# A change to a kernel

A Trainium2 kernel in Tile. Each change is traced through the code before it is run; then its result is given, and at the end why.

## The inputs

From the reference program:

~~~python
D_MODEL = 1024
BATCH = 1
SEQ = 1024
DEPTH = 1
DEC_BATCH = 8
DEC_SEQ = 1
PAST_LEN = 1024
PAGE_SIZE = 128
H_RET = 4
DK_RET = D_MODEL // 8
DV_RET = D_MODEL // 8
RET_WIDTH = H_RET * DV_RET
H_DIFF = 4
DH_DIFF = D_MODEL // 16
DV_DIFF = 2 * DH_DIFF
DIFF_WIDTH = H_DIFF * DV_DIFF
MIX_WIDTH = RET_WIDTH + DIFF_WIDTH
IN_SPLITS = (H_RET * DK_RET, H_RET * DK_RET, H_RET * DV_RET, RET_WIDTH,
             H_DIFF * 2 * DH_DIFF, H_DIFF * 2 * DH_DIFF, H_DIFF * DV_DIFF)
IN_WIDTH = sum(IN_SPLITS)
D_FF = ((8 * D_MODEL // 3 + 127) // 128) * 128
CONV_W = 3
RET_CHUNK = 128
Q_BLOCK = 128
EPS = 1e-6
NEG_INF = -1e30
kernel_name = "hybrid_retention_diffattn_convffn_step"
_drawn_inputs = setup_inputs
def setup_inputs(seed: int = 0) -> dict:
    key = jax.random.key(seed)
    ks = jax.random.split(key, 24)
    f32 = jnp.float32
    n_pages = PAST_LEN // PAGE_SIZE
    n_pool = (5 * DEC_BATCH * n_pages + 3) // 4
    nrm = lambda k, shape, s: jax.random.normal(k, shape, f32) * s
    perm = jax.random.permutation(ks[0], n_pool)[:DEC_BATCH * n_pages]
    return {
        'x_prompt': nrm(ks[1], (BATCH, SEQ, D_MODEL), 1.0),
        'x_sample': nrm(ks[2], (DEC_BATCH, DEC_SEQ, D_MODEL), 1.0),
        'state_ret': nrm(ks[3], (DEPTH, DEC_BATCH, H_RET, DK_RET, DV_RET), 0.5),
        'cache_k': nrm(ks[4], (DEPTH, n_pool, PAGE_SIZE, H_DIFF, 2, DH_DIFF), 1.0),
        'cache_v': nrm(ks[5], (DEPTH, n_pool, PAGE_SIZE, H_DIFF, DV_DIFF), 1.0),
        'state_conv': nrm(ks[6], (DEPTH, DEC_BATCH, CONV_W - 1, D_FF), 1.0),
        'page_table': perm.reshape(DEC_BATCH, n_pages).astype(jnp.int32),
        'norm_mix_pre': 1.0 + nrm(ks[7], (DEPTH, D_MODEL), 0.02),
        'norm_mix_post': 1.0 + nrm(ks[8], (DEPTH, D_MODEL), 0.02),
        'w_in': nrm(ks[9], (DEPTH, D_MODEL, IN_WIDTH), D_MODEL ** -0.5),
        'w_o': nrm(ks[10], (DEPTH, MIX_WIDTH, D_MODEL), MIX_WIDTH ** -0.5),
        'lambda_q1': nrm(ks[11], (DEPTH, DH_DIFF), 0.1),
        'lambda_k1': nrm(ks[12], (DEPTH, DH_DIFF), 0.1),
        'lambda_q2': nrm(ks[13], (DEPTH, DH_DIFF), 0.1),
        'lambda_k2': nrm(ks[14], (DEPTH, DH_DIFF), 0.1),
        'subln_g': 1.0 + nrm(ks[15], (DEPTH, DV_DIFF), 0.02),
        'norm_ffn_pre': 1.0 + nrm(ks[16], (DEPTH, D_MODEL), 0.02),
        'norm_ffn_post': 1.0 + nrm(ks[17], (DEPTH, D_MODEL), 0.02),
        'w_ffn_in': nrm(ks[18], (DEPTH, D_MODEL, 2 * D_FF), D_MODEL ** -0.5),
        'conv_w': nrm(ks[19], (DEPTH, CONV_W, D_FF), CONV_W ** -0.5),
        'conv_b': nrm(ks[20], (DEPTH, D_FF), 0.01),
        'w_ffn_out': nrm(ks[21], (DEPTH, D_FF, D_MODEL), D_FF ** -0.5),
    }
def setup_inputs(seed=0):
    import zlib
    import numpy as np
    out = dict(_drawn_inputs(seed))
    spreads = {}
    factors = {'norm_mix_post': 3.628,
     'subln_g': 4.24,
     'norm_ffn_pre': 2.974,
     'norm_ffn_post': 4.963,
     'conv_b': 8.0}
    for name, (base, spread) in spreads.items():
        noise = np.random.default_rng([zlib.crc32(name.encode()), seed]).standard_normal(out[name].shape)
        drawn = base * np.exp(spread * noise) if base else spread * noise
        out[name] = __import__('jax').numpy.asarray(drawn.astype(out[name].dtype))
    for name, factor in factors.items():
        out[name] = (out[name] * factor).astype(out[name].dtype)
    return out
~~~

## The kernel

This version passes the check below. Parts that the changes do not touch are left out, as marked.

~~~python
import math
from contextlib import ExitStack
import concourse.bass as bass
import concourse.tile as tile
from concourse import mybir
from concourse.bass import ds
from concourse._compat import with_exitstack
F32 = mybir.dt.float32
F32R = mybir.dt.float32r
I32 = mybir.dt.int32
AF = mybir.ActivationFunctionType
ALU = mybir.AluOpType
AX = mybir.AxisListType
PS = bass.MemoryType.PSUM
DR = bass.MemoryType.DRAM
P = 128
D = 1024
T = 1024
NS = 8
TT = T + NS
SEG = TT // 3
YN = 256
YS = (TT - YN) // 2
ND = D // P
DFF = 2816
NF = DFF // P
H = 4
NPAGE = 8
NPOOL = 80
EPS = 1e-6
LAM0 = 0.8 - 0.6 * math.exp(0.0)
RSC = 128.0 ** -0.5
C_ID, C_ONE, C_KD, C_EV, C_OD, C_M8, C_SEL, C_M2, C_NH = 0, 128, 256, 260, 261, 262, 270, 302, 430
C_W = 438
def col_blocks(n):
    return [(c, min(P, n - c)) for c in range(0, n, P)]
D_RATE, R_RATE, K_PACE, V_PACE = 1.42, 0.88, 3.0, 2.35
PG_BUFS, AHEAD, TAIL = 4, 2, 2
V_AHEAD, V_POOL = 3, (1,)
WARM = 11
@with_exitstack
def step_kernel(ctx: ExitStack, tc: tile.TileContext, gam, g128, xT, w_in, w_o, w_f, w_y, norms, ngb, cst, subln,
# ... lines 43 to 45 left out
    def opened(name, side="left"):
        cm = tc.tile_pool(name=name, bufs=1, side=side, reuse_waits="tile")
        return cm, cm.__enter__()
    def closed(*cms):
        for cm in cms:
            cm.__exit__(None, None, None)
    c_cm, cp = opened("consts")
    w_cm, wp = opened("weights")
    sp_cm, sp = opened("segs", "right")
    dp = ctx.enter_context(tc.tile_pool(name="spill", bufs=1, space=DR))
    qa = ctx.enter_context(tc.tile_pool(name="banks", bufs=1, space=PS))
    NB = {"mm": 2, "S": 3, "t": 2, "o": 1}
    def bank(tag, name):
        return qa.tile([P, 512], F32, tag=tag, bufs=NB[tag], name=name)
    def bank4(tag, name):
        return bank(tag, name).rearrange("p (a b) -> p a b", b=P)
    gn = cp.tile([P, 4, ND], F32, name="gn")
    nc.scalar.dma_start(gn, norms)
    ct = cp.tile([P, C_W], F32, name="ct")
    nc.scalar.dma_start(ct, cst)
    ident = ct[:, C_ID:C_ID + P]
    ones = ct[:, C_ONE:C_ONE + P]
    nh = ct[:, C_NH:C_NH + 8]
    ones_r = cp.tile([P, P], F32R, name="ones_r")
    nc.vector.tensor_copy(ones_r, ones)
    x1d = dp.tile([P, ND, TT], F32, name="x1d")
    md = [dp.tile([P, TT], F32, name=f"md{i}") for i in range(8)]
    warm = cp.tile([P, 1], F32, name="warm")
# ... lines 74 to 76 left out
    def load_w(src):
        raw = wp.tile([P, ND, P], F32, tag="wraw", bufs=2, name="wraw")
        raw_dmas.append(nc.sync.dma_start(raw, src).ins)
        return raw
    def split_w(raw, pl=None, tag="", parts=1, bufs=2):
        pl = pl or wp
        hi = pl.tile([P, ND, P], F32R, tag="wh" + tag, bufs=bufs, name="wh")
        lo = pl.tile([P, ND, P], F32R, tag="wl" + tag, bufs=bufs, name="wl")
        for i in range(parts):
            k = slice(i * ND // parts, (i + 1) * ND // parts)
            nc.scalar.activation(hi[:, k], raw[:, k], AF.Copy)
            nc.vector.tensor_tensor(lo[:, k], raw[:, k], hi[:, k].bitcast(F32), ALU.subtract)
        return hi, lo
    def prod3(ps, wh, wl, ah, al, order, n0, n1, first=True, last=True):
        for i, k in enumerate(order):
            nc.tensor.matmul(ps, lhsT=wh[:, k, :], rhs=ah[:, k, n0:n1], start=(first and i == 0), stop=False)
            nc.tensor.matmul(ps, lhsT=wh[:, k, :], rhs=al[:, k, n0:n1], start=False, stop=False)
            nc.tensor.matmul(ps, lhsT=wl[:, k, :], rhs=ah[:, k, n0:n1], start=False,
                             stop=(last and i == len(order) - 1))
    def rstd_1(pl, acc):
        n = acc.shape[1]
        blks = col_blocks(n)
        nb = len(blks)
        n1 = bank("t", "n1")[:, 0:nb]
        nc.vector.memset(n1[:, nb - 1:nb], 0.0)
        for b, (c, w) in enumerate(blks):
            nc.tensor.matmul(n1[0:w, b:b + 1], lhsT=acc[:, c:c + w], rhs=ones[:, 0:1], start=True, stop=True)
        ms = pl.tile([P, nb], F32, tag="ms", bufs=2, name="ms")
        nc.vector.tensor_scalar(ms, n1, 1.0 / D, EPS, ALU.mult, ALU.add)
        rr = pl.tile([P, nb], F32, tag="rr", bufs=2, name="rr")
        nc.gpsimd.tensor_tensor(rr, ms, nh[:, 0:nb], ALU.pow)
        rs = pl.tile([P, 2, nb], F32R, tag="rs", bufs=2, name="rs")
        nc.vector.tensor_copy(rs[:, 0, :], rr)
        nc.vector.tensor_tensor(rs[:, 1, :], rr, rs[:, 0, :].bitcast(F32), ALU.subtract)
        dg = pl.tile([P, 2, n], F32R, tag="dg", bufs=1, name="dg")
        for b, (c, w) in enumerate(blks):
            for i in range(2):
                nc.vector.tensor_scalar(dg[:, i, c:c + w], ident[:, 0:w], rs[:, i, b:b + 1].bitcast(F32), None,
                                        ALU.mult)
        return dg
    def rstd_2(dg):
        n = dg.shape[2]
        bc = bank("t", "bc")[:, 0:n]
        for i in range(2):
            nc.tensor.matmul(bc, lhsT=ones_r, rhs=dg[:, i, :], start=(i == 0), stop=(i == 1))
        return bc
    def new_acc(pl, bufs=1, n=SEG):
        return pl.tile([P, n], F32, tag="acc", bufs=bufs, name="acc")
    def add_sq(pl, acc, src, first, eng, dve=False, bufs=3):
        if first:
            nc.scalar.activation(acc, src, AF.Square)
        else:
            sq = pl.tile([P, acc.shape[1]], F32, tag="sq", bufs=bufs, name="sq")
            if dve:
                nc.vector.tensor_tensor(sq, src, src, ALU.mult)
            else:
                nc.scalar.activation(sq, src, AF.Square)
            eng.tensor_tensor(acc, acc, sq, ALU.add)
    pa_cm, pa = opened("pa")
    px_cm, px = opened("px")
    wz = px.tile([P, 512], mybir.dt.bfloat16, name="wz")
    nc.vector.memset(wz, 0.0)
    wps = bank("t", "wps")
    for _ in range(WARM):
        nc.tensor.matmul(wps, lhsT=wz[:, 0:P], rhs=wz, start=True, stop=True)
    def aux(shape=None, name="aux", dt=F32):
        return pb.tile(shape or [P, TT], dt, tag="aux", bufs=8, name=name)
    rbc = pa.tile([P, TT], F32, name="rbc")
    raws = [wp.tile([P, ND, P], F32, tag="wraw", bufs=2, name="wraw") for _ in range(2)]
    raws.append(px.tile([P, ND, P], F32, name="wraw"))
    xraw = [px.tile([P, ND, SEG], F32, name=f"xraw{s}") for s in range(3)]
# ... lines 148 to 157 left out
    zs = pa.tile([P, 28, NS], F32, name="zs")
    nc.gpsimd.memset(zs, 0.0)
    xhl, accs = [], []
    def prep_x(s):
        a = sp.tile([P, ND, SEG + 2], F32R, tag="seg", bufs=6, name="xh")
        b = sp.tile([P, ND, SEG + 2], F32R, tag="seg", bufs=6, name="xl")
        for k in range(ND):
            nc.scalar.activation(a[:, k, 0:SEG], xraw[s][:, k, :], AF.Identity, scale=gn[:, 0, k:k + 1])
            nc.vector.scalar_tensor_tensor(b[:, k, 0:SEG], xraw[s][:, k, :], gn[:, 0, k:k + 1],
                                           a[:, k, 0:SEG].bitcast(F32), ALU.mult, ALU.subtract)
        xhl.append((a, b))
    def squares_x(s):
        acc = new_acc(px)
        for k in range(ND):
            add_sq(px, acc, xraw[s][:, k, :], k == 0, nc.gpsimd, dve=(k % 4 == 3))
        return acc
    def x_rstd(s, dg):
        bc = rstd_2(dg)
        nc.vector.tensor_copy(rbc[:, s * SEG:(s + 1) * SEG], bc)
    Z = {}
    seen = set()
    def z_unit(e, s, w, ps):
        prod3(ps, *w, *xhl[s], range(ND), 0, SEG)
    def z_evac(e, s, ps):
        scale = 0.125 if 16 <= e < 20 else (RSC if 4 <= e < 8 else 1.0)
        if e not in Z:
            Z[e] = pa.tile([P, TT], F32, tag="zT", bufs=8, name="z")
        seen.add((e, s))
        z = Z[e]
        sl = slice(s * SEG, (s + 1) * SEG)
        nc.vector.scalar_tensor_tensor(z[:, sl], ps, scale, rbc[:, sl], ALU.mult, ALU.mult)
        if 12 <= e < 16:
            nc.scalar.activation(z[:, sl], z[:, sl], AF.Silu)
        if s == 2:
            nc.gpsimd.tensor_copy(zs[:, e, :], z[:, T:TT])
            if 20 <= e < 24:
                nc.scalar.dma_start(kT[e - 20], z)
            if 24 <= e < 28:
                nc.scalar.dma_start(vT[e - 24], z)
# ... lines 197 to 199 left out
    for s in range(3):
# ... lines 201 to 204 left out
        if s == 0:
            for k in range(ND):
                for i in range(2):
                    prod3(units[i][2], *w3[i], *xhl[0], [k], 0, SEG, first=(k == 0), last=(k == ND - 1))
            z_unit(head[2], 0, w3[2], units[2][2])
            dg = rstd_1(px, squares_x(0))
        else:
            for i, (e, _, ps) in enumerate(units):
                z_unit(e, s, w3[i], ps)
                if i == 1:
                    x_rstd(s - 1, dg)
                    for p in pend:
                        z_evac(*p)
                    pend = []
            if s == 1:
                dg = rstd_1(px, squares_x(1))
        pend += units
    w_next = split_w(load_w(w_in[17]))
    raw_next = load_w(w_in[21])
    def x_last(dg):
        x_rstd(2, dg)
        for p in pend:
            z_evac(*p)
    LATE = {}
    def tail_a():
        nonlocal pb, pd, pk, msd, nlam, lcol, gs
        pb_cm, pb = opened("pb")
        pd_cm, pd = opened("pd")
        LATE["pk"], pk = opened("pk", "right")
        LATE.update(pb=pb_cm, pd=pd_cm)
        msd = pb.tile([P, 4, NS], F32, name="msd")
        lam_t = aux([P, 4, 64], name="lam_t")
        nc.scalar.dma_start(lam_t, lams)
        lsc = aux([P, 64], name="lsc")
        ld = pa.tile([P, 2], F32, name="ld")
        for i in range(2):
            nc.vector.tensor_tensor_reduce(lsc, lam_t[:, 2 * i, :], lam_t[:, 2 * i + 1, :], 1.0, 0.0,
                                           ALU.mult, ALU.add, ld[:, i:i + 1])
        le = pa.tile([P, 2], F32, name="le")
        nc.scalar.activation(le, ld, AF.Exp)
        nlam = pa.tile([P, 1], F32, name="nlam")
        nc.vector.scalar_tensor_tensor(nlam, le[:, 1:2], LAM0, le[:, 0:1], ALU.subtract, ALU.subtract)
        lcol = pa.tile([P, 1], F32, name="lcol")
        nc.vector.scalar_tensor_tensor(lcol, ct[:, C_OD:C_OD + 1], nlam, ct[:, C_EV:C_EV + 1],
                                       ALU.mult, ALU.add)
        gs = pa.tile([P, 1], F32, name="gs")
        nc.scalar.dma_start(gs, subln)
    pb = pd = pk = msd = nlam = lcol = gs = None
    def m_out(name):
        return pb.tile([P, TT], F32, tag="mt", bufs=1, name=name)
    def transpose4(src, evac):
        tp = bank4("t", "tp")
        for i, a in enumerate(src):
            nc.tensor.transpose(tp[:, i, :], a, ident)
        evac(tp[:, 0:len(src), :])
    def blocks(z, g):
        return [z[:, (4 * g + i) * P:(4 * g + i + 1) * P] for i in range(4)]
    def sub_norm(on, n, c=1.0):
        ss = pa.tile([P, n], F32, tag="ss", bufs=2, name="ss")
        for i in range(n):
            sq = pb.tile([P, P], F32, tag="sqn", bufs=2, name="sqn")
            nc.scalar.activation(sq, on[:, i, :], AF.Square, accum_out=ss[:, i:i + 1])
        nc.vector.tensor_scalar(ss, ss, 1.0 / (c * c * P), EPS / (c * c), ALU.mult, ALU.add)
        rr = pa.tile([P, n], F32, tag="rrn", bufs=2, name="rrn")
        nc.gpsimd.tensor_tensor(rr, ss, nh[:, 0:n], ALU.pow)
        nc.vector.tensor_tensor(on, on, rr.unsqueeze(2).broadcast_to([P, n, P]), ALU.mult)
    def diff_head(h):
        zq, zk, zv = Z.pop(16 + h), Z.pop(20 + h), Z.pop(24 + h)
        bias = aux([P, 1024], name="bias")
        nc.sync.dma_start(bias, alibi[h])
        lo_h, hi_h = slice(0, 64), slice(64, 128)
        ks = [pd.tile([P, 1024], F32R, name=f"ks{m}", tag=f"ks{m}") for m in range(2)]
        qs = [pd.tile([P, 1024], F32R, name=f"qs{m}", tag=f"qs{m}") for m in range(2)]
        kl = pd.tile([P, 1024], F32R, name="kl", tag="kl")
        ql = aux([P, 1024], name="ql", dt=F32R)
        nc.scalar.activation(qs[0], zq[:, 0:T], AF.Copy)
        nc.scalar.activation(ks[0], zk[:, 0:T], AF.Copy)
        nc.vector.tensor_tensor(ql, zq[:, 0:T], qs[0].bitcast(F32), ALU.subtract)
        nc.vector.tensor_tensor(kl, zk[:, 0:T], ks[0].bitcast(F32), ALU.subtract)
        nc.sync.dma_start(ks[1][lo_h].bitcast(F32), ks[0][hi_h].bitcast(F32))
        nc.sync.dma_start(ks[1][hi_h].bitcast(F32), ks[0][hi_h].bitcast(F32))
        nc.sync.dma_start(qs[1][hi_h].bitcast(F32), qs[0][hi_h].bitcast(F32))
        nc.sync.dma_start(qs[1][lo_h].bitcast(F32), ql[hi_h].bitcast(F32))
        nc.sync.dma_start(ks[0][hi_h].bitcast(F32), ks[0][lo_h].bitcast(F32))
        nc.sync.dma_start(qs[0][hi_h].bitcast(F32), ql[lo_h].bitcast(F32))
        vn = zv[:, 0:T].rearrange("p (a b) -> p a b", b=P)
        for g in range(2):
            transpose4(blocks(zv, g), lambda tp: nc.scalar.activation(vn[:, 4 * g:4 * g + 4, :], tp, AF.Copy))
        yield
        A = {}
        R0 = {}
        OP = {}
        def score(i, m, n0, w, pt, mn):
            r = slice(64 * m, 64 * m + 64)
            n1 = min(w, n0 + 512)
            sps = bank("S", "sps")[:, 0:n1 - n0]
            q = slice(i * P, (i + 1) * P)
            nc.tensor.matmul(sps, lhsT=qs[m][:, q], rhs=ks[m][:, n0:n1], start=True, stop=False)
            nc.tensor.matmul(sps, lhsT=qs[m][r, q], rhs=kl[r, n0:n1], start=False, stop=True)
            mo = pa.tile([P, 1], F32, tag="mn", bufs=6, name="mn")
            nc.vector.tensor_tensor_reduce(pt[:, n0:n1], sps, bias[:, 1024 - w + n0:1024 - w + n1],
                                           -1.0, mn, ALU.add, ALU.min, mo)
            return mo
        def tr(i):
            p0, p1 = A[i]
            for j0 in range(0, i + 1, 4):
                nj = min(4, i + 1 - j0)
                transpose4([p0[:, (j0 + j) * P:(j0 + j + 1) * P] for j in range(nj)],
                           lambda tp: nc.scalar.activation(
                               p1[:, j0 * P:(j0 + nj) * P].rearrange("p (a b) -> p a b", b=P), tp, AF.Copy))
        def av_mm(i):
            g, il = divmod(i, 4)
            if il == 0:
                OP[g] = bank4("o", "ops")
            _, at = A.pop(i)
            for j in range(i + 1):
                nc.tensor.matmul(OP[g][:, il, :], lhsT=at[:, j * P:(j + 1) * P], rhs=vn[:, j, :],
                                 start=(j == 0), stop=(j == i))
        def post1(g):
            on = pb.tile([P, 4, P], F32, tag="on", bufs=1, name="on")
            nc.vector.tensor_tensor(on, OP.pop(g), R0[g].unsqueeze(2).broadcast_to([P, 4, P]), ALU.mult)
            sub_norm(on, 4, 1.0 - LAM0)
            return on
        def post2(g, on):
            transpose4([on[:, i, :] for i in range(4)],
                       lambda tp: nc.scalar.activation(
                           mt[:, 512 * g:512 * g + 512].rearrange("p (a b) -> p a b", b=P), tp,
                           AF.Identity, scale=gs))
        on0 = None
        mt = m_out("mtd")
        for i in range(8):
            w = (i + 1) * P
            if i > 1:
                tr(i - 2)
            if i % 4 == 0:
                R0[i // 4] = pa.tile([P, 4], F32, tag="r0", bufs=2, name="r0")
            sm = pa.tile([P, 2], F32, tag="sm", bufs=4, name="sm")
            pm_ = []
            for m in range(2):
                pt = aux([P, 1024], name="pt")
                mn = score(i, m, 0, w, pt, 3e38)
                if m == 1 and i > 1:
                    av_mm(i - 2)
                    if i == 5:
                        on0 = post1(0)
                if w > 512:
                    mn = score(i, m, 512, w, pt, mn)
                nc.scalar.activation(pt[:, 0:w], pt[:, 0:w], AF.Exp, bias=mn, scale=-1.0,
                                     accum_out=sm[:, m:m + 1])
                pm_.append(pt)
            p0, p1 = pm_
            rs = pa.tile([P, 2], F32, tag="rs", bufs=4, name="rs")
            nc.vector.reciprocal(rs, sm)
            nc.vector.tensor_copy(R0[i // 4][:, i % 4:i % 4 + 1], rs[:, 0:1])
            cf = pa.tile([P, 1], F32, tag="cf", bufs=4, name="cf")
            nc.vector.scalar_tensor_tensor(cf, sm[:, 0:1], nlam, rs[:, 1:2], ALU.mult, ALU.mult)
            nc.vector.scalar_tensor_tensor(p0[:, 0:w], p1[:, 0:w], cf, p0[:, 0:w], ALU.mult, ALU.add)
            A[i] = (p0, p1)
            yield
            if i == 6:
                post2(0, on0)
        tr(6)
        av_mm(6)
        yield
        tr(7)
        av_mm(7)
        on1 = post1(1)
        yield
        yield
        post2(1, on1)
        nc.sync.dma_start(md[4 + h][:, 0:T], mt[:, 0:T])
        yield
    PR = {}
    def pr_tile(shape, name, dt=F32, **kw):
        return PR["pool"].tile(shape, dt, name=name, **kw)
    def sample_attention():
        ptt = pk.tile([1, NS * NPAGE], I32, name="ptt")
# ... lines 382 to 385 left out
        q8 = pk.tile([NS, 512], F32, tag="qb", bufs=2, name="q8")
        nc.scalar.activation(q8, q_ps[0:NS, :], AF.Copy)
        q8d = dp.tile([NS, 512], F32, name="q8d")
        nc.sync.dma_start(q8d, q8)
        sc = pk.tile([P, NPAGE, H, 32], F32, tag="sc", name="sc")
        nc.gpsimd.memset(sc, 0.0)
        pz = pk.tile([P, H, 32], F32, tag="s5", bufs=3, name="pz")
        nc.gpsimd.memset(pz, 0.0)
        vd = pk.tile([P, H, 32], F32, tag="s5", bufs=3, name="vd")
        nc.gpsimd.memset(vd, 0.0)
        ez = pk.tile([P, 40], F32, name="ez")
# ... lines 397 to 399 left out
        def page(i):
            src = kpool if i < NS * NPAGE else vpool
            i %= NS * NPAGE
            with ExitStack() as es:
                if not page_dmas:
                    es.enter_context(tc.issue_after(raw_dmas[6]))
                if len(page_dmas) >= 8:
                    es.enter_context(tc.issue_after(page_dmas[-8]))
                reg = nc.sync.value_load(ptt[0:1, i:i + 1], min_val=0, max_val=NPOOL - 1)
            pg = pk.tile([P, H, P], F32, name="pg", tag="pg", bufs=PG_BUFS)
            page_dmas.append(nc.sync.dma_start(pg, src[ds(reg, 1)].rearrange("a p h e -> (a p) h e")).ins)
            return pg
        def qrow(b):
            qb = pk.tile([P, 512], F32, tag="qb", bufs=2, name="qb")
            nc.sync.dma_start(qb, q8d[b:b + 1, :].broadcast_to([P, 512]))
            return qb
# ... lines 416 to 418 left out
        def get(ahead):
            while len(pages) < ahead + 1 and todo:
                pages.append(page(todo.pop(0)))
            return pages.pop(0)
        yield
        q_next = qrow(0)
        held = None
        def reduce_page(kp, b, p):
            nc.vector.tensor_reduce(sc[:, p, :, 2 * b:2 * b + 2], kp.rearrange("p h (m e) -> p h m e", m=2),
                                    AX.X, ALU.add)
# ... lines 429 to 445 left out
        ps = sc.rearrange("p a h c -> p (a h c)")
        mna = 3e38
        for g in range(2):
# ... lines 449 to 451 left out
            bis = pk.tile([P, 512], F32, tag="qb", bufs=2, name="bis")
            nc.sync.dma_start(bis, alibi_s[:, 512 * g:512 * g + 512])
            mo = pa.tile([P, 1], F32, tag="mn", bufs=6, name="mna")
# ... lines 455 to 461 left out
        sv = pk.tile([P, 8], F32, name="sv")
# ... lines 463 to 465 left out
        nc.scalar.activation(ps, ps, AF.Exp, bias=mns, scale=-1.0, accum_out=sma)
        nc.scalar.activation(pnw, snb, AF.Exp, bias=mns, scale=1.0)
# ... lines 468 to 471 left out
        selc = pk.tile([P, 32], F32, name="selc")
        nc.vector.tensor_scalar(selc, ct[:, C_SEL:C_SEL + 32], cfs, None, ALU.mult)
        dx = pk.tile([P, 128], F32, tag="s5", bufs=3, name="dx")
# ... lines 475 to 482 left out
        at = pk.tile([P, NPAGE, NS, H], F32, name="at")
# ... lines 484 to 487 left out
        vx = pk.tile([P, P], F32, tag="s5", bufs=3, name="vx")
# ... lines 489 to 491 left out
        on_s = pk.tile([P, 1, P], F32, tag="s5", bufs=3, name="on_s")
# ... lines 493 to 507 left out
        for b0 in range(0, NS, 2):
            accs_v = [pk.tile([P, H, P], F32, tag="qb", bufs=2, name="acc_v") for _ in range(2)]
# ... lines 510 to 539 left out
    def ret_head(h):
        zq, zk, zv = Z.pop(h), Z.pop(4 + h), Z.pop(8 + h)
# ... lines 542 to 548 left out
        for g in range(2):
            aps = bank4("S", "aps")
            for i in range(4):
                c = slice((4 * g + i) * P, (4 * g + i + 1) * P)
                nc.tensor.matmul(aps[:, i, :], lhsT=zk[:, c], rhs=zq[:, c], start=True, stop=True)
            nc.vector.tensor_tensor(att[:, 4 * g:4 * g + 4, :], aps, rd[:, 0:1, :].broadcast_to([P, 4, P]),
                                    ALU.mult)
        for g in range(2):
            transpose4(blocks(zv, g), lambda tp: nc.scalar.activation(vn[:, 4 * g:4 * g + 4, :], tp, AF.Copy))
        yield
        for g in range(2):
            transpose4(blocks(zk, g), lambda tp: nc.scalar.activation(
                kn[:, 4 * g:4 * g + 4, :], tp, AF.Identity, scale=ct[:, C_KD + h:C_KD + h + 1]))
        nc.gpsimd.tensor_tensor(qd, qd, rd[:, 1:2, :].broadcast_to([P, 8, P]), ALU.mult)
        yield
        st = aux([P, 8, P], name="st")
        for g in range(2):
# ... lines 566 to 569 left out
            for i in range(4):
# ... lines 571 to 573 left out
                else:
                    nc.vector.scalar_tensor_tensor(st[:, c, :], st[:, c - 1, :], g128[h], kvp[:, i, :],
                                                   ALU.mult, ALU.add)
        nc.scalar.dma_start(rsp[h], st[:, 7, :])
        qs, ks, vs = zs[:, h, :], zs[:, 4 + h, :], zs[:, 8 + h, :]
        q8 = PR["q8"]
        for j in range(2):
# ... lines 581 to 613 left out
        on = att
# ... lines 615 to 652 left out
    def sides():
        for h in range(H):
            while not all((e, 2) in seen for e in (16 + h, 20 + h, 24 + h)):
                yield
            yield from diff_head(h)
        closed(LATE["pd"])
        PR["cm"], PR["pool"] = opened("pr")
        PR["q8"] = pr_tile([P, NS, 32], "q8")
        nc.gpsimd.memset(PR["q8"], 0.0)
        for h in range(H):
            while not all((e, 2) in seen for e in (h, 4 + h, 8 + h)):
                yield
            yield from ret_head(h)
    def stage_m(s, ks):
        n = SEG if s < 2 or ks[0] < 4 else SEG - NS
        ms = PR["pool"].tile([P, 4, SEG], F32, tag="ms", bufs=2, name="ms")
        for i, k in enumerate(ks):
            nc.sync.dma_start(ms[:, i, 0:n], md[k][:, s * SEG:s * SEG + n])
        return ms
    side = sides()
    credit = pages_due = 0.0
    blocks_left = [17, 21, 25, 18, 19, 22, 26, 23, 27] + \
        [e for h in range(H) for e in (4 + h, h, 8 + h, 12 + h)]
    done = 3
    for n, e in enumerate(blocks_left):
# ... lines 678 to 683 left out
        for s in range(3):
            ps = bank(("mm", "mm", "S" if "pool" in PR else "mm")[s], "ps_in")[:, 0:SEG]
            z_unit(e, s, w, ps)
            if n == 0 and s == 0:
                dg = rstd_1(px, squares_x(2))
            if n == 0 and s == 1:
                x_last(dg)
                closed(px_cm)
                tail_a()
            z_evac(e, s, ps)
            if done >= 4:
                credit += D_RATE if e >= 16 else R_RATE
                while credit >= 1.0:
                    next(side, None)
                    credit -= 1.0
            if e == 19 and s == 2:
                PR["pager"] = sample_attention()
            if "pager" in PR:
                pages_due += V_PACE if "v" in PR else K_PACE
                while pages_due >= 1:
                    pages_due -= 1
                    if next(PR["pager"], 0) == 0:
                        del PR["pager"]
                        break
        done += 1
    order = [4, 5, 6, 7, 0, 1, 2, 3]
    mhl = [[sp.tile([P, ND, SEG + 2], F32R, tag="seg", bufs=6, name=n) for n in ("mh", "ml")] for _ in range(3)]
    def split_m(s, src, k0, nk, c0=0, n=SEG):
        a, b = mhl[s]
        o = (slice(None), slice(k0, k0 + nk), slice(c0, c0 + n))
        nc.scalar.activation(a[o], src, AF.Copy)
        nc.vector.tensor_tensor(b[o], src, a[o].bitcast(F32), ALU.subtract)
    def split_last(s):
        split_m(s, PR["last"][:, s * SEG:(s + 1) * SEG].unsqueeze(1), 3, 1)
    first = {}
# ... lines 719 to 750 left out
    def norms_stage(s, acc, mix):
        yield
        dg = rstd_1(pw, acc)
        yield
        yield
        bc = rstd_2(dg)
        x1 = pw.tile([P, ND, SEG], F32, tag="x1", name="x1")
# ... lines 758 to 768 left out
        yield
        dg = rstd_1(pw, acc2)
        yield
        yield
        bc = rstd_2(dg)
        a = sp.tile([P, ND, SEG + 2], F32R, tag="seg", bufs=6, name="hh")
        b = sp.tile([P, ND, SEG + 2], F32R, tag="seg", bufs=6, name="hl")
        if s == 0:
            zt = pw.tile([P, ND, 2], F32, name="zt")
# ... lines 778 to 783 left out
        for d in range(ND):
            t = pw.tile([P, SEG], F32, tag="sq", bufs=3, name="ht")
# ... lines 786 to 796 left out
    for s in range(3):
        mh, ml = mhl[s]
        acc = new_acc(pw, 2)
        mix = []
        for d in range(ND):
# ... lines 802 to 811 left out
            mx = pw.tile([P, SEG], F32, tag="mix", bufs=8, name="mix")
# ... lines 813 to 822 left out
    cwt = ft.tile([P, NF, 3], F32, name="cwt")
    nc.scalar.dma_start(cwt, cw)
    cbt = ft.tile([P, NF], F32, name="cbt")
    nc.scalar.dma_start(cbt, cb)
    sct = ft.tile([P, NF, NS, 2], F32, name="sct")
    nc.scalar.dma_start(sct, sconv)
    gsm = ft.tile([P, NF, NS], F32, name="gsm")
    usm = ft.tile([P, NF, NS], F32, name="usm")
    cpt = ft.tile([P, NF, 2], F32, name="cpt")
    def bank_f(name):
        nonlocal rot
        rot += 1
        return bank(("mm", "S", "S", "mm", "S", "o")[rot % 6], name)
    def ffn_in(j, s, wg, wu):
# ... lines 837 to 842 left out
        c = ft.tile([P, SEG], F32, tag="c", bufs=3, name="c")
# ... lines 844 to 854 left out
    def wpair(j):
        where = (ft, "2") if j % 2 else (None, "")
        return split_w(load_w(w_f[j]), *where), split_w(load_w(w_f[NF + j]), *where)
    def ffn_samples():
        sc1 = ft.tile([P, NF, NS], F32, name="sc1")
        sc2 = ft.tile([P, NF, NS], F32, name="sc2")
# ... lines 861 to 875 left out
    a01 = f1.tile([P, NF, 2 * SEG], F32, name="a01")
# ... lines 877 to 883 left out
    for _ in chain:
# ... lines 885 to 887 left out
    a2 = f2.tile([P, NF, SEG], F32, name="a2")
    av.append(a2)
    for _ in ffn_in(0, 2, *wj[0]):
        pass
    w_next = wpair(2)
    for _ in ffn_in(1, 2, *wj[1]):
# ... lines 894 to 904 left out
    py_cm, py = opened("py", "right")
    def finish(part, acc, fv, x1):
        dg = rstd_1(py, acc)
        yield
        bc = rstd_2(dg)
        bs = py.tile([P, YS], F32, tag="bs", name="bs")
        nc.scalar.activation(bs, bc, AF.Copy)
        yield
        for d in range(ND):
            nc.vector.tensor_tensor(fv[:, d, :], fv[:, d, :], bs, ALU.mult)
            nc.gpsimd.tensor_tensor(x1[:, d, :], x1[:, d, :], fv[:, d, :], ALU.add)
            nc.sync.dma_start(yT[part, :, d, :], x1[:, d, :])
            yield
    def split_y(raw, pl=None, bufs=2):
        pl = pl or wp
        wh = pl.tile([P, 2, 512], F32R, tag="wh", bufs=bufs, name="wyh")
        wl = pl.tile([P, 2, 512], F32R, tag="wl", bufs=bufs, name="wyl")
        nc.scalar.activation(wh, raw, AF.Copy)
        nc.vector.tensor_tensor(wl, raw, wh.bitcast(F32), ALU.subtract)
        return wh, wl
    def split_a(n, srcs):
        ah = py.tile([P, n], F32R, tag="ah", bufs=4, name="ah")
        al = py.tile([P, n], F32R, tag="al", bufs=4, name="al")
        c = 0
        for src in srcs:
            o = slice(c, c + src.shape[1])
            c += src.shape[1]
            nc.scalar.activation(ah[:, o], src, AF.Copy)
            nc.vector.tensor_tensor(al[:, o], src, ah[:, o].bitcast(F32), ALU.subtract)
        return ah, al
    def load_t(part, g, f):
        raw = wp.tile([P, 2, 512], F32, tag="wraw", bufs=2, name="wyraw")
        nc.sync.dma_start(raw, w_y[g, f // 2])
        src = lambda i: ([a01[:, i, 0:YS]] if part == 0 else [a01[:, i, YS:2 * SEG], a2[:, i, YN:SEG]])
        return (*split_y(raw), [split_a(YS, src(f + i)) for i in range(2)])
    def load_n(f):
        pl, bufs = (py, 1) if f % 3 == 1 else (wp, 2)
        raw = pl.tile([P, 2, 512], F32, tag="wraw", bufs=bufs, name="wyraw")
        nc.sync.dma_start(raw, w_y[:, f // 2, :, f % 2].rearrange("g p c -> p g c"))
        return (*split_y(raw, pl, bufs), split_a(YN, [a2[:, f, 0:YN]]))
    loads = iter([(load_t, (p, g, f)) for p in range(2) for g in range(2) for f in range(0, NF, 2)]
                 + [(load_n, (f,)) for f in range(NF)])
    def load_next():
        f, args = next(loads, (None, None))
        return f(*args) if f else None
    chain = None
    y_next = load_next()
    for part in range(2):
        x1 = py.tile([P, ND, YS], F32, tag="x1", bufs=2, name="x1y")
# ... lines 954 to 958 left out
        fv = py.tile([P, ND, YS], F32, tag="fv", bufs=2, name="fv")
        acc = new_acc(py, 2, YS)
        for g in range(2):
            pss = [bank(t, "ps_y")[:, 0:YS] for t in (("S", "S", "mm", "mm"), ("S", "o", "t", "mm"))[g]]
            def step(f, i, d, wh, wl, ah, al):
                w = slice(d * P, d * P + P)
                nc.tensor.matmul(pss[d], lhsT=wh[:, i, w], rhs=ah, start=(f == 0), stop=False)
                nc.tensor.matmul(pss[d], lhsT=wh[:, i, w], rhs=al, start=False, stop=False)
                nc.tensor.matmul(pss[d], lhsT=wl[:, i, w], rhs=ah, start=False, stop=(f == NF - 1))
# ... lines 968 to 990 left out
    gb = py.tile([P, D], F32, name="gb")
    nc.sync.dma_start(gb, ngb)
    xt = py.tile([P, ND, YN], F32, tag="x1", bufs=2, name="xt")
    nc.sync.dma_start(xt, x1d[:, :, 2 * SEG:2 * SEG + YN])
    xn = py.tile([P, 2, D], F32, tag="x1", bufs=2, name="xn")
    fn = py.tile([P, 2, D], F32, tag="fv", bufs=2, name="fn")
    sn = py.tile([P, 2, 4], F32, name="sn")
    psn = [[bank(t, "ps_n") for t in ts] for ts in (("S", "S"), ("mm", "o"))]
    def step_n(f, b, c, wh, wl, ah, al):
        t = slice(b * P, b * P + P)
        nc.tensor.matmul(psn[b][c], lhsT=ah[:, t], rhs=wh[:, c], start=(f == 0), stop=False)
        nc.tensor.matmul(psn[b][c], lhsT=ah[:, t], rhs=wl[:, c], start=False, stop=False)
        nc.tensor.matmul(psn[b][c], lhsT=al[:, t], rhs=wh[:, c], start=False, stop=(f == NF - 1))
# ... lines 1004 to 1006 left out
        wh, wl, a = y_next.pop(0)
# ... lines 1008 to 1020 left out
    for _ in chain:
        pass
    for b in range(2):
        for c in range(2):
# ... lines 1025 to 1027 left out
            sq = py.tile([P, 512], F32, tag="sq", bufs=2, name="sqy")
# ... lines 1029 to 1051 left out
    hh, bb, mm = r // 32, (r % 32) // 2, r % 2
# ... lines 1053 to 1080 left out
def kernel(**inputs):
# ... lines 1082 to 1089 left out
    def cols(v):
        return v.reshape(-1, P).T
    def blk(w):
        kk, n = w.shape
        return w.reshape(kk // P, P, n // P, P).transpose(2, 1, 0, 3)
# ... lines 1095 to 1120 left out
    for n, v in ins.items():
        v = np.ascontiguousarray(v)
        arrays["in_" + n] = v
        args.append(nc.dram_tensor("in_" + n, v.shape, _mybir.dt.from_np(v.dtype), kind="ExternalInput").ap())
    for n, shape in outs.items():
        args.append(nc.dram_tensor("out_" + n, shape, _mybir.dt.float32, kind="ExternalOutput").ap())
# ... lines 1127 to 1142 left out
~~~

## The check

Each version is built for the chip and then run in the instruction-level simulator with its race detector on. The run must end, and the outputs must be finite and agree with the reference within bounds. A version can fail by a data race, a semaphore race, a deadlock, NaN or inf, wrong values, a read of memory that it has not written, or a refusal by the build. The simulator fills memory that was never written with NaN and refuses most reads of bytes that still belong to an earlier tile. Tile gives a tile its slot at its first write; tiles of one tag take their slots in the order in which the code first writes them, while other ready work may be reordered; a deadlock over slots is found when the kernel is built.

## Change 1, to the kernel above

~~~diff
--- before.py
+++ after.py
@@ -34,7 +34,7 @@
 C_W = 438
 def col_blocks(n):
     return [(c, min(P, n - c)) for c in range(0, n, P)]
-D_RATE, R_RATE, K_PACE, V_PACE = 1.42, 0.88, 3.0, 2.35
+D_RATE, R_RATE, K_PACE, V_PACE = 1.35, 0.6, 1.0, 0.78
 PG_BUFS, AHEAD, TAIL = 4, 2, 2
 V_AHEAD, V_POOL = 3, (1,)
 WARM = 11
@@ -49,6 +49,7 @@
     def closed(*cms):
         for cm in cms:
             cm.__exit__(None, None, None)
+    ctx.enter_context(tc.manual_schedule(engines={mybir.EngineType.PE}))
     c_cm, cp = opened("consts")
     w_cm, wp = opened("weights")
     sp_cm, sp = opened("segs", "right")
@@ -108,12 +109,11 @@
         rs = pl.tile([P, 2, nb], F32R, tag="rs", bufs=2, name="rs")
         nc.vector.tensor_copy(rs[:, 0, :], rr)
         nc.vector.tensor_tensor(rs[:, 1, :], rr, rs[:, 0, :].bitcast(F32), ALU.subtract)
-        dg = pl.tile([P, 2, n], F32R, tag="dg", bufs=1, name="dg")
-        for b, (c, w) in enumerate(blks):
-            for i in range(2):
-                nc.vector.tensor_scalar(dg[:, i, c:c + w], ident[:, 0:w], rs[:, i, b:b + 1].bitcast(F32), None,
-                                        ALU.mult)
-        return dg
+        dg = pl.tile([P, 2 * nb, P], F32R, tag="dg", bufs=1, name="dg")
+        nc.vector.tensor_tensor(dg, ident.unsqueeze(1).broadcast_to([P, 2 * nb, P]),
+                                rs.bitcast(F32).rearrange("p a b -> p (a b)").unsqueeze(2)
+                                .broadcast_to([P, 2 * nb, P]), ALU.mult)
+        return dg.rearrange("p (a b) c -> p a (b c)", a=2)[:, :, 0:n]
     def rstd_2(dg):
         n = dg.shape[2]
         bc = bank("t", "bc")[:, 0:n]
@@ -207,17 +207,18 @@
                 for i in range(2):
                     prod3(units[i][2], *w3[i], *xhl[0], [k], 0, SEG, first=(k == 0), last=(k == ND - 1))
             z_unit(head[2], 0, w3[2], units[2][2])
-            dg = rstd_1(px, squares_x(0))
+            acc = squares_x(0)
         else:
             for i, (e, _, ps) in enumerate(units):
                 z_unit(e, s, w3[i], ps)
+                if i == 0:
+                    dg = rstd_1(px, acc)
                 if i == 1:
                     x_rstd(s - 1, dg)
                     for p in pend:
                         z_evac(*p)
                     pend = []
-            if s == 1:
-                dg = rstd_1(px, squares_x(1))
+            acc = squares_x(s)
         pend += units
     w_next = split_w(load_w(w_in[17]))
     raw_next = load_w(w_in[21])
@@ -268,43 +269,58 @@
         rr = pa.tile([P, n], F32, tag="rrn", bufs=2, name="rrn")
         nc.gpsimd.tensor_tensor(rr, ss, nh[:, 0:n], ALU.pow)
         nc.vector.tensor_tensor(on, on, rr.unsqueeze(2).broadcast_to([P, n, P]), ALU.mult)
-    def diff_head(h):
-        zq, zk, zv = Z.pop(16 + h), Z.pop(20 + h), Z.pop(24 + h)
+    ready = {}
+    def diff_prep(h):
+        zq, zk = Z.pop(16 + h), Z.pop(20 + h)
         bias = aux([P, 1024], name="bias")
         nc.sync.dma_start(bias, alibi[h])
         lo_h, hi_h = slice(0, 64), slice(64, 128)
         ks = [pd.tile([P, 1024], F32R, name=f"ks{m}", tag=f"ks{m}") for m in range(2)]
         qs = [pd.tile([P, 1024], F32R, name=f"qs{m}", tag=f"qs{m}") for m in range(2)]
-        kl = pd.tile([P, 1024], F32R, name="kl", tag="kl")
-        ql = aux([P, 1024], name="ql", dt=F32R)
+        kl = [pd.tile([P, 1024], F32R, name="kl0", tag="kl"), aux([P, 1024], name="kl1", dt=F32R)]
+        ql = zq[:, 0:T].bitcast(F32R)
+        nc.scalar.activation(ks[0], zk[:, 0:T], AF.Copy)
         nc.scalar.activation(qs[0], zq[:, 0:T], AF.Copy)
-        nc.scalar.activation(ks[0], zk[:, 0:T], AF.Copy)
+        nc.vector.tensor_tensor(kl[0], zk[:, 0:T], ks[0].bitcast(F32), ALU.subtract)
         nc.vector.tensor_tensor(ql, zq[:, 0:T], qs[0].bitcast(F32), ALU.subtract)
-        nc.vector.tensor_tensor(kl, zk[:, 0:T], ks[0].bitcast(F32), ALU.subtract)
         nc.sync.dma_start(ks[1][lo_h].bitcast(F32), ks[0][hi_h].bitcast(F32))
         nc.sync.dma_start(ks[1][hi_h].bitcast(F32), ks[0][hi_h].bitcast(F32))
         nc.sync.dma_start(qs[1][hi_h].bitcast(F32), qs[0][hi_h].bitcast(F32))
+        nc.sync.dma_start(kl[1][lo_h].bitcast(F32), kl[0][hi_h].bitcast(F32))
+        nc.sync.dma_start(kl[1][hi_h].bitcast(F32), kl[0][hi_h].bitcast(F32))
         nc.sync.dma_start(qs[1][lo_h].bitcast(F32), ql[hi_h].bitcast(F32))
         nc.sync.dma_start(ks[0][hi_h].bitcast(F32), ks[0][lo_h].bitcast(F32))
+        nc.sync.dma_start(kl[0][hi_h].bitcast(F32), kl[0][lo_h].bitcast(F32))
         nc.sync.dma_start(qs[0][hi_h].bitcast(F32), ql[lo_h].bitcast(F32))
+        ready[h] = (ks, qs, kl, bias)
+    def have(*es):
+        return all((e, 2) in seen for e in es)
+    def diff_head(h):
+        if h not in ready:
+            diff_prep(h)
+            yield
+        ks, qs, kl, bias = ready.pop(h)
+        zv = Z.pop(24 + h)
         vn = zv[:, 0:T].rearrange("p (a b) -> p a b", b=P)
         for g in range(2):
             transpose4(blocks(zv, g), lambda tp: nc.scalar.activation(vn[:, 4 * g:4 * g + 4, :], tp, AF.Copy))
-        yield
+            yield
         A = {}
         R0 = {}
         OP = {}
-        def score(i, m, n0, w, pt, mn):
-            r = slice(64 * m, 64 * m + 64)
-            n1 = min(w, n0 + 512)
-            sps = bank("S", "sps")[:, 0:n1 - n0]
-            q = slice(i * P, (i + 1) * P)
-            nc.tensor.matmul(sps, lhsT=qs[m][:, q], rhs=ks[m][:, n0:n1], start=True, stop=False)
-            nc.tensor.matmul(sps, lhsT=qs[m][r, q], rhs=kl[r, n0:n1], start=False, stop=True)
-            mo = pa.tile([P, 1], F32, tag="mn", bufs=6, name="mn")
-            nc.vector.tensor_tensor_reduce(pt[:, n0:n1], sps, bias[:, 1024 - w + n0:1024 - w + n1],
-                                           -1.0, mn, ALU.add, ALU.min, mo)
-            return mo
+        def score(i, m, w, pt):
+            mn = 3e38
+            for n0 in range(0, w, 512):
+                n1 = min(w, n0 + 512)
+                sps = bank("S", "sps")[:, 0:n1 - n0]
+                q = slice(i * P, (i + 1) * P)
+                nc.tensor.matmul(sps, lhsT=qs[m][:, q], rhs=ks[m][:, n0:n1], start=True, stop=False)
+                nc.tensor.matmul(sps, lhsT=qs[m][:, q], rhs=kl[m][:, n0:n1], start=False, stop=True)
+                mo = pa.tile([P, 1], F32, tag="mn", bufs=6, name="mn")
+                nc.vector.tensor_tensor_reduce(pt[:, n0:n1], sps, bias[:, 1024 - w + n0:1024 - w + n1],
+                                               -1.0, mn, ALU.add, ALU.min, mo)
+                mn = mo
+            return mn
         def tr(i):
             p0, p1 = A[i]
             for j0 in range(0, i + 1, 4):
@@ -330,48 +346,48 @@
                        lambda tp: nc.scalar.activation(
                            mt[:, 512 * g:512 * g + 512].rearrange("p (a b) -> p a b", b=P), tp,
                            AF.Identity, scale=gs))
-        on0 = None
+        on = None
         mt = m_out("mtd")
-        for i in range(8):
+        for i in range(10):
             w = (i + 1) * P
-            if i > 1:
-                tr(i - 2)
-            if i % 4 == 0:
-                R0[i // 4] = pa.tile([P, 4], F32, tag="r0", bufs=2, name="r0")
-            sm = pa.tile([P, 2], F32, tag="sm", bufs=4, name="sm")
-            pm_ = []
+            if i < 8:
+                if i % 4 == 0:
+                    R0[i // 4] = pa.tile([P, 4], F32, tag="r0", bufs=2, name="r0")
+                sm = pa.tile([P, 2], F32, tag="sm", bufs=4, name="sm")
+                pm_ = []
             for m in range(2):
-                pt = aux([P, 1024], name="pt")
-                mn = score(i, m, 0, w, pt, 3e38)
-                if m == 1 and i > 1:
+                if i < 8:
+                    pt = aux([P, 1024], name="pt")
+                    mn = score(i, m, w, pt)
+                    nc.scalar.activation(pt[:, 0:w], pt[:, 0:w], AF.Exp, bias=mn, scale=-1.0,
+                                         accum_out=sm[:, m:m + 1])
+                    pm_.append(pt)
+                    yield
+                if i > 1 and m == 0:
+                    tr(i - 2)
+                    yield
+                if i > 1 and m == 1:
                     av_mm(i - 2)
                     if i == 5:
-                        on0 = post1(0)
-                if w > 512:
-                    mn = score(i, m, 512, w, pt, mn)
-                nc.scalar.activation(pt[:, 0:w], pt[:, 0:w], AF.Exp, bias=mn, scale=-1.0,
-                                     accum_out=sm[:, m:m + 1])
-                pm_.append(pt)
-            p0, p1 = pm_
-            rs = pa.tile([P, 2], F32, tag="rs", bufs=4, name="rs")
-            nc.vector.reciprocal(rs, sm)
-            nc.vector.tensor_copy(R0[i // 4][:, i % 4:i % 4 + 1], rs[:, 0:1])
-            cf = pa.tile([P, 1], F32, tag="cf", bufs=4, name="cf")
-            nc.vector.scalar_tensor_tensor(cf, sm[:, 0:1], nlam, rs[:, 1:2], ALU.mult, ALU.mult)
-            nc.vector.scalar_tensor_tensor(p0[:, 0:w], p1[:, 0:w], cf, p0[:, 0:w], ALU.mult, ALU.add)
-            A[i] = (p0, p1)
-            yield
-            if i == 6:
-                post2(0, on0)
-        tr(6)
-        av_mm(6)
-        yield
-        tr(7)
-        av_mm(7)
-        on1 = post1(1)
-        yield
-        yield
-        post2(1, on1)
+                        on = post1(0)
+                    yield
+            if i == 7:
+                post2(0, on)
+                if h < H - 1 and have(17 + h, 21 + h):
+                    diff_prep(h + 1)
+            if i < 8:
+                p0, p1 = pm_
+                rs = pa.tile([P, 2], F32, tag="rs", bufs=4, name="rs")
+                nc.vector.reciprocal(rs, sm)
+                nc.vector.tensor_copy(R0[i // 4][:, i % 4:i % 4 + 1], rs[:, 0:1])
+                cf = pa.tile([P, 1], F32, tag="cf", bufs=4, name="cf")
+                nc.vector.scalar_tensor_tensor(cf, sm[:, 0:1], nlam, rs[:, 1:2], ALU.mult, ALU.mult)
+                nc.vector.scalar_tensor_tensor(p0[:, 0:w], p1[:, 0:w], cf, p0[:, 0:w], ALU.mult, ALU.add)
+                A[i] = (p0, p1)
+        on = post1(1)
+        for _ in range(4):
+            yield
+        post2(1, on)
         nc.sync.dma_start(md[4 + h][:, 0:T], mt[:, 0:T])
         yield
     PR = {}
@@ -553,12 +569,14 @@
                 nc.tensor.matmul(aps[:, i, :], lhsT=zk[:, c], rhs=zq[:, c], start=True, stop=True)
             nc.vector.tensor_tensor(att[:, 4 * g:4 * g + 4, :], aps, rd[:, 0:1, :].broadcast_to([P, 4, P]),
                                     ALU.mult)
+            yield
         for g in range(2):
             transpose4(blocks(zv, g), lambda tp: nc.scalar.activation(vn[:, 4 * g:4 * g + 4, :], tp, AF.Copy))
-        yield
+            yield
         for g in range(2):
             transpose4(blocks(zk, g), lambda tp: nc.scalar.activation(
                 kn[:, 4 * g:4 * g + 4, :], tp, AF.Identity, scale=ct[:, C_KD + h:C_KD + h + 1]))
+            yield
         nc.gpsimd.tensor_tensor(qd, qd, rd[:, 1:2, :].broadcast_to([P, 8, P]), ALU.mult)
         yield
         st = aux([P, 8, P], name="st")
@@ -574,6 +592,7 @@
                 else:
                     nc.vector.scalar_tensor_tensor(st[:, c, :], st[:, c - 1, :], g128[h], kvp[:, i, :],
                                                    ALU.mult, ALU.add)
+            yield
         nc.scalar.dma_start(rsp[h], st[:, 7, :])
         qs, ks, vs = zs[:, h, :], zs[:, 4 + h, :], zs[:, 8 + h, :]
         q8 = PR["q8"]
@@ -652,7 +671,8 @@
         yield
     def sides():
         for h in range(H):
-            while not all((e, 2) in seen for e in (16 + h, 20 + h, 24 + h)):
+            while not have(16 + h, 20 + h, 24 + h):
+                idle.append(h)
                 yield
             yield from diff_head(h)
         closed(LATE["pd"])
@@ -660,7 +680,8 @@
         PR["q8"] = pr_tile([P, NS, 32], "q8")
         nc.gpsimd.memset(PR["q8"], 0.0)
         for h in range(H):
-            while not all((e, 2) in seen for e in (h, 4 + h, 8 + h)):
+            while not have(h, 4 + h, 8 + h):
+                idle.append(4 + h)
                 yield
             yield from ret_head(h)
     def stage_m(s, ks):
@@ -669,8 +690,22 @@
         for i, k in enumerate(ks):
             nc.sync.dma_start(ms[:, i, 0:n], md[k][:, s * SEG:s * SEG + n])
         return ms
+    idle = []
     side = sides()
     credit = pages_due = 0.0
+    def tick(e):
+        nonlocal credit, pages_due
+        credit += D_RATE if e >= 16 else R_RATE
+        while credit >= 1.0:
+            next(side, None)
+            credit -= 1.0
+        if "pager" in PR:
+            pages_due += V_PACE if "v" in PR else K_PACE
+            while pages_due >= 1:
+                pages_due -= 1
+                if next(PR["pager"], 0) == 0:
+                    del PR["pager"]
+                    break
     blocks_left = [17, 21, 25, 18, 19, 22, 26, 23, 27] + \
         [e for h in range(H) for e in (4 + h, h, 8 + h, 12 + h)]
     done = 3
@@ -683,28 +718,19 @@
             early = stage_m(0, [4, 5, 6, 7])
         for s in range(3):
             ps = bank(("mm", "mm", "S" if "pool" in PR else "mm")[s], "ps_in")[:, 0:SEG]
-            z_unit(e, s, w, ps)
+            for ks in ((0, 1, 2), (3, 4, 5), (6, 7)):
+                prod3(ps, *w, *xhl[s], ks, 0, SEG, first=(ks[0] == 0), last=(ks[-1] == ND - 1))
+                if n or s == 2:
+                    tick(e)
             if n == 0 and s == 0:
-                dg = rstd_1(px, squares_x(2))
+                dg = rstd_1(px, acc)
             if n == 0 and s == 1:
                 x_last(dg)
                 closed(px_cm)
                 tail_a()
             z_evac(e, s, ps)
-            if done >= 4:
-                credit += D_RATE if e >= 16 else R_RATE
-                while credit >= 1.0:
-                    next(side, None)
-                    credit -= 1.0
             if e == 19 and s == 2:
                 PR["pager"] = sample_attention()
-            if "pager" in PR:
-                pages_due += V_PACE if "v" in PR else K_PACE
-                while pages_due >= 1:
-                    pages_due -= 1
-                    if next(PR["pager"], 0) == 0:
-                        del PR["pager"]
-                        break
         done += 1
     order = [4, 5, 6, 7, 0, 1, 2, 3]
     mhl = [[sp.tile([P, ND, SEG + 2], F32R, tag="seg", bufs=6, name=n) for n in ("mh", "ml")] for _ in range(3)]
@@ -753,6 +779,7 @@
         dg = rstd_1(pw, acc)
         yield
         yield
+        yield
         bc = rstd_2(dg)
         x1 = pw.tile([P, ND, SEG], F32, tag="x1", name="x1")
         nc.sync.dma_start(x1, xT[s])
@@ -768,6 +795,7 @@
         yield
         yield
         dg = rstd_1(pw, acc2)
+        yield
         yield
         yield
         bc = rstd_2(dg)
@@ -904,7 +932,9 @@
     closed(ft_cm, sp_cm)
     py_cm, py = opened("py", "right")
     def finish(part, acc, fv, x1):
+        yield
         dg = rstd_1(py, acc)
+        yield
         yield
         bc = rstd_2(dg)
         bs = py.tile([P, YS], F32, tag="bs", name="bs")
@@ -913,7 +943,7 @@
         for d in range(ND):
             nc.vector.tensor_tensor(fv[:, d, :], fv[:, d, :], bs, ALU.mult)
             nc.gpsimd.tensor_tensor(x1[:, d, :], x1[:, d, :], fv[:, d, :], ALU.add)
-            nc.sync.dma_start(yT[part, :, d, :], x1[:, d, :])
+            nc.gpsimd.dma_start(yT[part, :, d, :], x1[:, d, :])
             yield
     def split_y(raw, pl=None, bufs=2):
         pl = pl or wp
~~~

### Trace

1. Hunks in order.
   - Four pace constants change.
   - `tc.manual_schedule(engines={PE})` is entered.
   - `rstd_1` builds `dg` as `[P, 2*nb, P]` in one VectorE op.
   - The first loop over s moves `rstd_1` after the next unit, through `acc`.
   - `diff_prep` is split off. `kl` becomes two full tiles (`kl` tag, one `aux`), and `ql` lives in the `zT` slot of `zq`.
   - `score` covers all column blocks. The loop over i runs to 10 with more yields, and `diff_prep(h + 1)` comes at i = 7.
   - `ret_head` gets yields, and `sides` gets `idle`.
   - `tick` runs after each third of a z unit.
   - Extra yields go into `norms_stage` and `finish`. The yT store moves to the gpsimd queue.

2. `dg`: for n = 344 the blocks are 128, 128, 88, so nb = 3. `rs` viewed as `p (a b)` has 6 columns, and the product with `ident` gives `[P,6,128]`. Merging (b c) is contiguous, and `[:, :, 0:n]` gives `[P,2,344]`, so `dg.shape[2]` is still n. Rows 88..127 of the last `n1` column come from the `memset`, hence finite. For n = 388 the tile is 1024 floats against 776, which is 992 bytes more; the total cannot be formed. Both SBUF inputs start at partition 0. No fault.

3. First loop: at s = 1, i = 0, `rstd_1(px, acc)` reads the `acc` of `squares_x(0)`. `x_rstd(s - 1, dg)` at i = 1 follows. At s = 2 the same holds for 1, and the n = 0, s = 0 block uses the `acc` of s = 2. The `acc` tag has one buffer, and each `rstd_1` reads it before the next `squares_x`. This closes by the order of the lines.

4. Scores: is `kl[m]` right on all 128 rows? `kl[1]` takes both halves from `kl[0][hi_h]` before `kl[0][hi_h]` is overwritten from `lo_h`; Tile orders the write after the reads. `qs[0]` holds q-high of map 0 over q-low; `qs[1]` holds q-low over q-high of map 1. Each matches a doubled `kl`, so the sum adds the q-low·k-low term. Values are right. `ql` in place over `zq` is element by element, after `qs[0]` has read it.

5. `aux`, 8 slots: during trip i, there are bias, `kl1` and two tiles each of i, i-1, i-2, making 8. At i = 7, `av_mm(5)` has been emitted before `diff_prep`, so bias, `kl1`, four tiles of 6 and 7, plus the new bias and `kl1` make 8. The old `ks`, `qs`, `kl` have had their last read in `score(7)`. It fits.

6. Question: with TensorE kept in code order, can a slot wait on a later matmul? `zT` has `bufs=8`, so the paces matter. Side steps per diff head: 2 transposes, 2+2 for i = 0 and 1, 24 for i = 2..7, 2+2 for i = 8 and 9, then 5, making 39; head 0 has one more. Heads end at steps 40, 79, 118, 157. `av_mm(7)` of a head is in its step 34, so for head 3 it is step 118 + 34 = 152. It is the last reader of `vn`, which is `Z[27]`.

7. Ticks: n = 0 ticks only at s = 2, giving 3. n = 1..8 give 9 each, making 75 ticks at 1.35, credit 101.25. From n = 9 each tick adds 0.6. No idle step comes before: 22 is seen at credit 64.8 (`diff_prep(2)` about step 72), 26 at 76.95 (head 2 starts at 80), 23 and 27 well before head 3. Step 152 needs 50.75 / 0.6 = 84.6, so the 85th tick, which is 9·9 + 4: the fourth tick of n = 18.

8. Which `z` tiles live then? From n = 9 the blocks are 4, 0, 8, 12, 5, 1, 9, 13, 6, 2. `ret_head(0)` cannot start before step 157, so none of 4, 0, 8, 12, 5, 1, 9 has been read there. `Z[26]` is gone with head 2 at about 118, and 19 and 23 after `diff_prep(3)` near step 111. At n = 15 live are 27, 4, 0, 8, 12, 5, 1, 9: eight, all slots. The gate read of 12 falls in left-out lines of `ret_head`; nothing printed reads it to an end before.

9. At n = 16, e = 13: `z_evac(13, 0, ps)` first writes a ninth `zT` tile. It must wait for `Z[27]`, whose release needs `av_mm(7)` of head 3, emitted at n = 18. Its `ps` sits in `mm`, which has `"mm": 2`. `"pool"` is not in `PR` before `closed(LATE["pd"])`, after head 3, so all three units of a block take `mm`. s = 0 and s = 1 fill both banks, and s = 2 needs the bank that `z_evac(13, 0)` has not read. TensorE stops there. With `manual_schedule` on TensorE the later `av_mm(7)` stays behind it. The circle is matmul of (13, 2) → bank → `z_evac(13, 0)` → slot of `Z[27]` → `av_mm(7)` → behind that matmul.

10. Does the old code count the same way? Old heads took 12 to 13 steps, so `av_mm(7)` of head 3 was near step 50. Credit was 34.08 after n = 8, then 0.88 three times a block, so it came about n = 15, before e = 13; TensorE work could also be reordered. The new rates scale ret-phase credit by about 2.05 (0.6·9 against 0.88·3) while the steps of a head tripled. That is the difference.

11. Other places: `finish` storing yT from gpsimd has no cast, and Tile orders it after the add. `tick` first runs after `tail_a` sets `pb`, by `if n or s == 2`. The `early = stage_m(...)` condition is left out. `sample_attention` bank use is mostly left out. None is needed for the verdict.

12. Weighing: values, dtypes and `aux` slots hold. The slot circle over `zT` follows from the counts 152 against n = 16 and does not depend on timing, only on TensorE following code order. It would be met while the schedule is built. The forecast is a deadlock over `zT` and `mm` slots.

Verdict before the run: it deadlocks (chance of passing: 12 in 100).

### Result

The version deadlocked.

~~~text
DeadlockException: Deadlock detected!
Tile wh_4824 (needed by I-4826, InstActivation from kernel.py::88) is waiting for a slot of tag 'wh' (without tag= or offset=, a tile's tag is its name) of pool 'weights' (bufs=2); all of that tag's slots are held by wh_4357, wh_4571.
Tile z_4649 (needed by I-4650, InstTensorScalarPtr from kernel.py::188) is waiting for a slot of tag 'zT' of pool 'pa' (bufs=8); all of that tag's slots are held by z_2645, z_2975, z_3239, z_3521, z_3768, z_3975, z_4204, z_4433.
Tile ps_in_4735 (needed by I-4736, InstMatmult from kernel.py::93) is waiting for a slot of tag 'mm' of pool 'banks' (bufs=2); all of that tag's slots are held by ps_in_4577, ps_in_4652.
Tile wraw_5081 (needed by I-5082, InstDMACopy from kernel.py::80) is waiting for a slot of tag 'wraw' (without tag= or offset=, a tile's tag is its name) of pool 'weights' (bufs=2); all of that tag's slots are held by wraw_4575, wraw_4828.
Tile acc_v_5166 (needed by I-5179, InstTensorScalarPtr from kernel.py::539) is waiting for a slot of tag 'qb' of pool 'pk' (bufs=2); all of that tag's slots are held by acc_v_4522, acc_v_4523.
Tile pg_5213 (needed by I-5214, InstDMACopy from kernel.py::426) is waiting for a slot of tag 'pg' (without tag= or offset=, a tile's tag is its name) of pool 'pk' (bufs=4); all of that tag's slots are held by pg_5005, pg_5050, pg_5071, pg_5177.
If the tiles on a line above must be live at the same time, raise bufs= for their tag or give some of them another tag.
  line 1157, in kernel: with _tile.TileContext(nc) as tc:
~~~

## Trying a fix

Steps 7 to 9 found it. `z_4649` is the ninth `zT` tile, `ps_in_4577` and `ps_in_4652` hold `mm`, and `ps_in_4735` is the matmul TensorE stops at. `R_RATE` 0.6 emits `av_mm(7)` of head 3 too late; the repair must supply it before n = 16.

~~~diff
--- before.py
+++ after.py
@@ -35,5 +35,5 @@
 def col_blocks(n):
     return [(c, min(P, n - c)) for c in range(0, n, P)]
-D_RATE, R_RATE, K_PACE, V_PACE = 1.35, 0.6, 1.0, 0.78
+D_RATE, R_RATE, K_PACE, V_PACE = 1.35, 1.1, 1.0, 0.78
 PG_BUFS, AHEAD, TAIL = 4, 2, 2
 V_AHEAD, V_POOL = 3, (1,)
~~~

Step 152 needs 50.75 / 1.1, so the 47th tick after n = 8, in n = 14, ahead of e = 13. By the end of n = 16 credit is 180.45, about 23 steps past the diff heads, and e = 6 needs the tiles of `ret_head(0)` next. The length of `ret_head` and its gate read are left out; more than about 30 steps would bring a second circle, and an early gate read could precede its tile. Both seem unlikely. Chance of passing: 72 in 100.

The patched version deadlocked.

~~~text
DeadlockException: Deadlock detected!
Tile x1_7672 (needed by I-7673, InstDMACopy from kernel.py::785) is waiting for a slot of tag 'x1' (without tag= or offset=, a tile's tag is its name) of pool 'pw' (bufs=1); all of that tag's slots are held by x1_7379.
Tile wraw_7943 (needed by I-7944, InstDMACopy from kernel.py::80) is waiting for a slot of tag 'wraw' (without tag= or offset=, a tile's tag is its name) of pool 'weights' (bufs=2); all of that tag's slots are held by wraw_7931, wraw_7937.
Tile wh_7933 (needed by I-7935, InstActivation from kernel.py::88) is waiting for a slot of tag 'wh' (without tag= or offset=, a tile's tag is its name) of pool 'weights' (bufs=2); all of that tag's slots are held by wh_6609, wh_6797.
[cut]
~~~

### A second try, on top of the first

The first fault is gone: no `zT` or `mm` line is printed, though the message is cut. `x1_7672` waits for `x1_7379`, and `pw` gives `x1` one slot. That slot ends with the last readers of its stage, likely in the left-out lines after the second `bc`. The change put a third `yield` before each `bc = rstd_2(dg)` of `norms_stage`, while TensorE keeps code order. The next stage's `mix` tiles reuse the eight `mix` slots, read likely after the first `bc`. Once the banks are full, a matmul of that stage waits for such a slot, and the `bc` matmul that would free it stands behind. `wh_7933` likely waits for matmuls behind the same point. The repair has to emit both `bc` matmuls directly after `rstd_1`, which needs no more SBUF than before.

~~~diff
--- before.py
+++ after.py
@@ -778,7 +778,4 @@
         yield
         dg = rstd_1(pw, acc)
-        yield
-        yield
-        yield
         bc = rstd_2(dg)
         x1 = pw.tile([P, ND, SEG], F32, tag="x1", name="x1")
@@ -796,7 +793,4 @@
         yield
         dg = rstd_1(pw, acc2)
-        yield
-        yield
-        yield
         bc = rstd_2(dg)
         a = sp.tile([P, ND, SEG + 2], F32R, tag="seg", bufs=6, name="hh")
~~~

Each `bc` now comes three steps of the chain earlier, so `mix` and `x1` slots are freed by matmuls that stand ahead of the next stage's blocked one. `rstd_1` and `rstd_2` use one `t` bank each, and `t` has two. Bank names and chain steps of the mix stage are left out, so the circle is inferred. TensorE may stop elsewhere, or `finish` may hide a further circle. Chance of passing: 50 in 100.

The patched version passed the check.

The pass bears out the pace and the yields together. The patch took out all six yields, of which two were added by the change and four were older, so the run does not show which of them closed the second circle, nor that both `bc` matmuls have to come directly after `rstd_1`. That `bc` closed the circle over `mix` was a guess at left-out lines. It cures the fault, giving up the overlap between `rstd_1` and `bc`, older yields included. "three steps" fits only the first `bc`; the second comes six earlier. "before n = 16" is too strict: units s = 0 and 1 of that block still precede the blocked matmul. The patched version was not run on a chip.

## Why change 1 failed

Under `manual_schedule`, every matmul on which the freeing of a slot depends has to stand, in TensorE's code order, ahead of the first matmul that waits on that slot, directly or through another engine. For `zT` this rests on the paces and the yields.

Before the change the last `av_mm(7)` was step 50, reached at n = 15, ahead of the ninth tile, and TensorE order was free.

The second fault follows the same rule in the mix stage. Each added yield of `norms_stage` moves a `bc` matmul later against the next stage's matmuls. Before the change two yields stood there, and the scheduler could move `bc` ahead of a blocked matmul. Which slot closed the circle rests on left-out lines. The rule comes from the code (order) and the messages (slots held).

On a chip. The build stops while the instructions are being ordered, so no program exists and nothing reaches a chip.

The trace in hindsight. The verdict was right, by a real cause, decided by steps 7 to 9. It was not the only one: step 1 lists the extra yields of `norms_stage`, but no later step follows them, and the first try's run met a second deadlock after the pace was raised.

The recount gives step 152, tick 85, n = 18 and the ninth tile at n = 16, all as written. Two side counts are loose, without effect. Step 8, "gone with head 2 at about 118": the last read of `Z[26]` is 79 + 34 = 113. Step 10, "Old heads took 12 to 13 steps": each took 13, which puts `av_mm(7)` of head 3 at 39 + 11 = 50.

The patched version passed, so its run includes the values that steps 2 to 4 argue for.

To carry over. When a change fixes TensorE to code order, or alters the yields or the pace of a side generator under such an order, count the step of each matmul that frees a tile against the first matmul that has to wait because one tile more than the tag's `bufs` is needed, and do so for every generator whose matmuls are interleaved with others.
